# Scratch-slot numbering for the first RMS norm, and matmul order and flags in the compression MLP's PSUM accumulation

A Trainium2 kernel in Tile, reviewed for correctness before it was run.

## The reference

~~~python
import jax, jax.numpy as jnp
from jax import lax
import numpy as np
D_MODEL = 2048
BATCH = 1
SEQ = 256
DEPTH = 1
D_MIX = 2 * D_MODEL
D_ATTN = D_MODEL // 1
D_SSM = D_MIX - D_ATTN
N_HEADS = 16
HEAD_DIM = D_ATTN // N_HEADS
N_KV_HEADS = 4
Q_PER_KV = N_HEADS // N_KV_HEADS
KV_DIM = N_KV_HEADS * HEAD_DIM
CMP_LEN = 32
CMP_STRIDE = 16
CMP_HIDDEN = 256
SEL_BLOCK = 64
N_SEL = 16
WINDOW = 512
Q_BLOCK = 128
SSM_HEAD_DIM = 64
SSM_HEADS = D_SSM // SSM_HEAD_DIM
SSM_GROUPS = 4
SSM_STATE = 128
SSM_CONV = 4
SSM_CHUNK = 256
D_CONV_CH = D_SSM + 2 * SSM_GROUPS * SSM_STATE
D_FF = 5632
FFN_CONV = 3
IN_SIZES = (D_SSM, D_CONV_CH, SSM_HEADS, D_ATTN, KV_DIM, KV_DIM, KV_DIM, KV_DIM, KV_DIM, KV_DIM, 3 * N_HEADS)
D_IN = D_SSM + D_CONV_CH + SSM_HEADS + D_ATTN + 6 * KV_DIM + 3 * N_HEADS
NORM_EPS = 1e-6
NEG_INF = -1e30
FORCE_SCORE = 1e4
kernel_name = 'hymba_ssd_nsa_convffn_block'
def rms_norm(x, w):
    xf = x.astype(jnp.float32)
    y = xf * lax.rsqrt(jnp.mean(xf * xf, axis=-1, keepdims=True) + NORM_EPS)
    return (y * w.astype(jnp.float32)).astype(x.dtype)
def masked_softmax(s, mask):
    p = jax.nn.softmax(jnp.where(mask, s, NEG_INF), axis=-1)
    return jnp.where(mask, p, 0.0)
def causal_depthwise_conv(u, w, b):
    k, c = w.shape
    y = lax.conv_general_dilated(u, w[:, None, :].astype(u.dtype), window_strides=(1,),
                                 padding=[(k - 1, 0)], dimension_numbers=('NWC', 'WIO', 'NWC'),
                                 feature_group_count=c)
    return y + b.astype(u.dtype)
def alibi_slopes(n):
    return 2.0 ** (-8.0 * jnp.arange(1, n + 1, dtype=jnp.float32) / n)
def ssd_chunked(xs, dt, a_log, d_skip, b_mat, c_mat):
    bsz, L = xs.shape[:2]
    G, R, P, N, Q = SSM_GROUPS, SSM_HEADS // SSM_GROUPS, SSM_HEAD_DIM, SSM_STATE, SSM_CHUNK
    n_chunks = -(-L // Q)
    pad = n_chunks * Q - L
    pad_l = lambda u: jnp.pad(u, [(0, 0), (0, pad)] + [(0, 0)] * (u.ndim - 2))
    f32 = jnp.float32
    x = pad_l(xs).reshape(bsz, n_chunks, Q, G, R, P).astype(f32)
    dtc = pad_l(dt).reshape(bsz, n_chunks, Q, G, R)
    bc = pad_l(b_mat).reshape(bsz, n_chunks, Q, G, N).astype(f32)
    cc = pad_l(c_mat).reshape(bsz, n_chunks, Q, G, N).astype(f32)
    A = -jnp.exp(a_log.astype(f32)).reshape(G, R)
    a = (dtc * A).transpose(0, 1, 3, 4, 2)
    a_cum = jnp.cumsum(a, axis=-1)
    causal = jnp.tril(jnp.ones((Q, Q), dtype=bool))
    decay_in = jnp.exp(jnp.where(causal, a_cum[..., :, None] - a_cum[..., None, :], NEG_INF))
    xdt = x * dtc[..., None]
    cb = jnp.einsum('bclgn,bcsgn->bcgls', cc, bc)
    y_diag = jnp.einsum('bcgrls,bcsgrp->bclgrp', cb[:, :, :, None] * decay_in, xdt)
    decay_out = jnp.exp(a_cum[..., -1:] - a_cum).transpose(0, 1, 4, 2, 3)
    states = jnp.einsum('bclgn,bclgrp->bcgrpn', bc, xdt * decay_out[..., None])
    chunk_decay = jnp.exp(a_cum[..., -1])
    def step(h, inp):
        s_c, d_c = inp
        return h * d_c[..., None, None] + s_c, h
    h0 = jnp.zeros((bsz, G, R, P, N), f32)
    _, prev = lax.scan(step, h0, (jnp.moveaxis(states, 1, 0), jnp.moveaxis(chunk_decay, 1, 0)))
    prev = jnp.moveaxis(prev, 0, 1)
    decay_to = jnp.exp(a_cum).transpose(0, 1, 4, 2, 3)
    y_off = jnp.einsum('bclgn,bcgrpn->bclgrp', cc, prev) * decay_to[..., None]
    y = y_diag + y_off + x * d_skip.astype(f32).reshape(G, R)[:, :, None]
    return y.reshape(bsz, n_chunks * Q, G * R * P)[:, :L].astype(xs.dtype)
def compress_blocks(kv, pos, w1, w2):
    L = kv.shape[2]
    n_cmp = (L - CMP_LEN) // CMP_STRIDE + 1
    idx = jnp.arange(n_cmp)[:, None] * CMP_STRIDE + jnp.arange(CMP_LEN)[None, :]
    blk = kv[:, :, idx] + pos.astype(kv.dtype)
    flat = blk.reshape(blk.shape[:3] + (CMP_LEN * HEAD_DIM,))
    return jax.nn.gelu(flat @ w1) @ w2
def nsa_attention(q, kc_raw, vc_raw, ks, vs, kw, vw, gate_logits, pos_k, w1_k, w2_k, pos_v, w1_v, w2_v):
    f32 = jnp.float32
    bsz, L = q.shape[:2]
    G, R = N_KV_HEADS, Q_PER_KV
    qh = q.reshape(bsz, L, G, R, HEAD_DIM).transpose(0, 2, 3, 1, 4)
    to_g = lambda u: u.transpose(0, 2, 1, 3)
    kc = compress_blocks(to_g(kc_raw), pos_k, w1_k, w2_k)
    vc = compress_blocks(to_g(vc_raw), pos_v, w1_v, w2_v)
    n_cmp = kc.shape[2]
    n_blk = L // SEL_BLOCK
    n_sel = min(N_SEL, n_blk)
    ksb = to_g(ks).reshape(bsz, G, n_blk, SEL_BLOCK, HEAD_DIM)
    vsb = to_g(vs).reshape(bsz, G, n_blk, SEL_BLOCK, HEAD_DIM)
    win_pad = ((0, 0), (0, 0), (WINDOW, 0), (0, 0))
    kw_pad = jnp.pad(to_g(kw), win_pad)
    vw_pad = jnp.pad(to_g(vw), win_pad)
    slopes = alibi_slopes(N_HEADS).reshape(G, R)[None, :, :, None, None]
    scale = HEAD_DIM ** -0.5
    cmp_end = jnp.arange(n_cmp) * CMP_STRIDE + CMP_LEN - 1
    a_r, b_r = SEL_BLOCK // CMP_STRIDE, CMP_LEN // CMP_STRIDE
    jb = jnp.arange(n_blk)
    mn = (jnp.arange(a_r)[:, None] + jnp.arange(b_r)[None, :]).reshape(-1)
    imp_idx = a_r * (jb[:, None] + 1) - 1 - mn[None, :] + (b_r - 1)
    bi = jnp.arange(bsz)[:, None, None, None]
    gi = jnp.arange(G)[None, :, None, None]
    offs_sel = jnp.arange(SEL_BLOCK)
    offs_win = jnp.arange(Q_BLOCK + WINDOW) - WINDOW
    def scores(s, dist):
        return s.astype(f32) * scale - slopes * dist.astype(f32)
    def query_block(qb):
        t0 = qb * Q_BLOCK
        t = t0 + jnp.arange(Q_BLOCK)
        qblk = lax.dynamic_slice_in_dim(qh, t0, Q_BLOCK, axis=3)
        dist_c = t[:, None] - cmp_end[None, :]
        p_c = masked_softmax(scores(jnp.einsum('bgrqd,bgkd->bgrqk', qblk, kc), dist_c), dist_c >= 0)
        o_c = jnp.einsum('bgrqk,bgkd->bgrqd', p_c.astype(vc.dtype), vc)
        p_pad = jnp.pad(p_c.sum(axis=2), ((0, 0), (0, 0), (0, 0), (b_r - 1, b_r - 1)))
        imp = p_pad[..., imp_idx].sum(-1)
        jt = (t // SEL_BLOCK)[:, None]
        forced = (jb == 0) | (jb == jt) | (jb == jt - 1)
        imp = jnp.where(forced, FORCE_SCORE, jnp.where(jb <= jt, imp, -1.0))
        _, sel = lax.top_k(imp, n_sel)
        k_sel = ksb[bi, gi, sel].reshape(bsz, G, Q_BLOCK, n_sel * SEL_BLOCK, HEAD_DIM)
        v_sel = vsb[bi, gi, sel].reshape(bsz, G, Q_BLOCK, n_sel * SEL_BLOCK, HEAD_DIM)
        pos_sel = (sel[..., None] * SEL_BLOCK + offs_sel).reshape(bsz, G, Q_BLOCK, n_sel * SEL_BLOCK)
        dist_s = (t[:, None] - pos_sel)[:, :, None]
        p_s = masked_softmax(scores(jnp.einsum('bgrqd,bgqkd->bgrqk', qblk, k_sel), dist_s), dist_s >= 0)
        o_s = jnp.einsum('bgrqk,bgqkd->bgrqd', p_s.astype(v_sel.dtype), v_sel)
        k_win = lax.dynamic_slice_in_dim(kw_pad, t0, Q_BLOCK + WINDOW, axis=2)
        v_win = lax.dynamic_slice_in_dim(vw_pad, t0, Q_BLOCK + WINDOW, axis=2)
        pos_w = t0 + offs_win
        dist_w = t[:, None] - pos_w[None, :]
        valid_w = (dist_w >= 0) & (dist_w < WINDOW) & (pos_w[None, :] >= 0)
        p_w = masked_softmax(scores(jnp.einsum('bgrqd,bgkd->bgrqk', qblk, k_win), dist_w), valid_w)
        o_w = jnp.einsum('bgrqk,bgkd->bgrqd', p_w.astype(v_win.dtype), v_win)
        return o_c, o_s, o_w
    o_c, o_s, o_w = lax.map(query_block, jnp.arange(L // Q_BLOCK))
    merge = lambda o: o.transpose(1, 2, 3, 0, 4, 5).reshape(bsz, G, R, L, HEAD_DIM).astype(f32)
    g = jax.nn.sigmoid(gate_logits.astype(f32)).reshape(bsz, L, 3, G, R).transpose(2, 0, 3, 4, 1)[..., None]
    o = g[0] * merge(o_c) + g[1] * merge(o_s) + g[2] * merge(o_w)
    return o.transpose(0, 3, 1, 2, 4).reshape(bsz, L, N_HEADS * HEAD_DIM).astype(q.dtype)
def setup_inputs(seed: int = 0) -> dict:
    key = jax.random.key(seed)
    ks = jax.random.split(key, 24)
    nrm = lambda k, shape, s: jax.random.normal(k, shape, jnp.float32) * s
    gain = lambda k, shape: 1.0 + 0.02 * jax.random.normal(k, shape, jnp.float32)
    dt0 = jnp.exp(jax.random.uniform(ks[5], (DEPTH, SSM_HEADS), jnp.float32, np.log(1e-3), np.log(1e-1)))
    return {
        'x': nrm(ks[0], (BATCH, SEQ, D_MODEL), 1.0),
        'mix_norm_w': gain(ks[1], (DEPTH, D_MODEL)),
        'w_in': nrm(ks[2], (DEPTH, D_MODEL, D_IN), D_MODEL ** -0.5),
        'ssm_conv_w': nrm(ks[3], (DEPTH, SSM_CONV, D_CONV_CH), SSM_CONV ** -0.5),
        'ssm_conv_b': nrm(ks[4], (DEPTH, D_CONV_CH), 0.01),
        'ssm_dt_bias': dt0 + jnp.log(-jnp.expm1(-dt0)),
        'ssm_a_log': jnp.log(jax.random.uniform(ks[6], (DEPTH, SSM_HEADS), jnp.float32, 1.0, 16.0)),
        'ssm_d': 1.0 + 0.1 * jax.random.normal(ks[7], (DEPTH, SSM_HEADS), jnp.float32),
        'ssm_norm_w': gain(ks[8], (DEPTH, D_SSM)),
        'cmp_pos_k': nrm(ks[9], (DEPTH, CMP_LEN, HEAD_DIM), 0.1),
        'cmp_w1_k': nrm(ks[10], (DEPTH, CMP_LEN * HEAD_DIM, CMP_HIDDEN), (CMP_LEN * HEAD_DIM) ** -0.5),
        'cmp_w2_k': nrm(ks[11], (DEPTH, CMP_HIDDEN, HEAD_DIM), CMP_HIDDEN ** -0.5),
        'cmp_pos_v': nrm(ks[12], (DEPTH, CMP_LEN, HEAD_DIM), 0.1),
        'cmp_w1_v': nrm(ks[13], (DEPTH, CMP_LEN * HEAD_DIM, CMP_HIDDEN), (CMP_LEN * HEAD_DIM) ** -0.5),
        'cmp_w2_v': nrm(ks[14], (DEPTH, CMP_HIDDEN, HEAD_DIM), CMP_HIDDEN ** -0.5),
        'attn_norm_w': gain(ks[15], (DEPTH, D_ATTN)),
        'w_out': nrm(ks[16], (DEPTH, D_MIX, D_MODEL), D_MIX ** -0.5),
        'ffn_norm_w': gain(ks[17], (DEPTH, D_MODEL)),
        'w_up': nrm(ks[18], (DEPTH, D_MODEL, 2 * D_FF), D_MODEL ** -0.5),
        'ffn_conv_w': nrm(ks[19], (DEPTH, FFN_CONV, 2 * D_FF), FFN_CONV ** -0.5),
        'ffn_conv_b': nrm(ks[20], (DEPTH, 2 * D_FF), 0.01),
        'w_down': nrm(ks[21], (DEPTH, D_FF, D_MODEL), D_FF ** -0.5),
        'final_norm_w': gain(ks[22], (D_MODEL,)),
    }
def reference(x, mix_norm_w, w_in, ssm_conv_w, ssm_conv_b, ssm_dt_bias, ssm_a_log, ssm_d, ssm_norm_w,
              cmp_pos_k, cmp_w1_k, cmp_w2_k, cmp_pos_v, cmp_w1_v, cmp_w2_v, attn_norm_w, w_out,
              ffn_norm_w, w_up, ffn_conv_w, ffn_conv_b, w_down, final_norm_w):
    bsz, L, _ = x.shape
    split_at = [int(v) for v in np.cumsum(IN_SIZES)[:-1]]
    kv_shape = lambda u: u.reshape(bsz, L, N_KV_HEADS, HEAD_DIM)
    for l in range(DEPTH):
        h = rms_norm(x, mix_norm_w[l])
        proj = h @ w_in[l]
        z, xbc, dt_raw, q, kc, vc, ksl, vsl, kwn, vwn, gl = jnp.split(proj, split_at, axis=-1)
        xbc = jax.nn.silu(causal_depthwise_conv(xbc, ssm_conv_w[l], ssm_conv_b[l]))
        xs, bm, cm = jnp.split(xbc, [D_SSM, D_SSM + SSM_GROUPS * SSM_STATE], axis=-1)
        dt = jax.nn.softplus(dt_raw.astype(jnp.float32) + ssm_dt_bias[l].astype(jnp.float32))
        y_ssm = ssd_chunked(xs.reshape(bsz, L, SSM_HEADS, SSM_HEAD_DIM), dt, ssm_a_log[l], ssm_d[l],
                            bm.reshape(bsz, L, SSM_GROUPS, SSM_STATE), cm.reshape(bsz, L, SSM_GROUPS, SSM_STATE))
        y_ssm = rms_norm(y_ssm * jax.nn.silu(z), ssm_norm_w[l])
        y_attn = nsa_attention(q.reshape(bsz, L, N_HEADS, HEAD_DIM), kv_shape(kc), kv_shape(vc),
                               kv_shape(ksl), kv_shape(vsl), kv_shape(kwn), kv_shape(vwn),
                               gl.reshape(bsz, L, 3, N_HEADS), cmp_pos_k[l], cmp_w1_k[l], cmp_w2_k[l],
                               cmp_pos_v[l], cmp_w1_v[l], cmp_w2_v[l])
        y_attn = rms_norm(y_attn, attn_norm_w[l])
        x = x + jnp.concatenate([y_attn, y_ssm], axis=-1) @ w_out[l]
        h = rms_norm(x, ffn_norm_w[l])
        u = causal_depthwise_conv(h @ w_up[l], ffn_conv_w[l], ffn_conv_b[l])
        gate, val = jnp.split(u, 2, axis=-1)
        x = x + (jax.nn.silu(gate) * val) @ w_down[l]
    return rms_norm(x, final_norm_w)
_drawn_inputs = setup_inputs
def setup_inputs(seed=0):
    import zlib
    import numpy as np
    out = dict(_drawn_inputs(seed))
    spreads = {}
    factors = {'ssm_conv_b': 7.616,
     'ssm_norm_w': 5.418,
     'cmp_pos_k': 8.0,
     'attn_norm_w': 5.035,
     'ffn_norm_w': 4.984,
     'ffn_conv_b': 8.0,
     'final_norm_w': 2.827}
    for name, (base, spread) in spreads.items():
        noise = np.random.default_rng([zlib.crc32(name.encode()), seed]).standard_normal(out[name].shape)
        drawn = base * np.exp(spread * noise) if base else spread * noise
        out[name] = __import__('jax').numpy.asarray(drawn.astype(out[name].dtype))
    for name, factor in factors.items():
        out[name] = (out[name] * factor).astype(out[name].dtype)
    return out
~~~

## The kernel before

This version deadlocked:

~~~text
DeadlockException: Deadlock detected!
Tile kcat0_2483 (needed by I-2484, InstMemset from kernel.py::452) is waiting for a slot of tag 'G20' of pool 'gp' (bufs=1); all of that tag's slots are held by mixw0_83.
Tile xsq_150 (needed by I-151, InstActivation from kernel.py::135) is waiting for a slot of tag 'G28' of pool 'gp' (bufs=1); all of that tag's slots are held by prow4_105.
Tile xsq_152 (needed by I-153, InstActivation from kernel.py::135) is waiting for a slot of tag 'G29' of pool 'gp' (bufs=1); all of that tag's slots are held by prow5_107.
Tile w2_3052 (needed by I-3053, InstDMACopy from kernel.py::477) is waiting for a slot of tag 'w2' (without tag= or offset=, a tile's tag is its name) of pool 'tmp' (bufs=1); all of that tag's slots are held by w2_2706.
Tile kcat1_2491 (needed by I-2492, InstMemset from kernel.py::452) is waiting for a slot of tag 'G21' of pool 'gp' (bufs=1); all of that tag's slots are held by mixw1_85.
Tile whi_327 (needed by I-329, InstActivation from kernel.py::58) is waiting for a slot of tag 'hi' of pool 'stage' (bufs=3); all of that tag's slots are held by whi_296, whi_300, whi_304.
Tile raw_392 (needed by I-393, InstDMACopy from kernel.py::189) is waiting for a slot of tag 'raw' (without tag= or offset=, a tile's tag is its name) of pool 'stage' (bufs=3); all of that tag's slots are held by raw_292, raw_294, raw_325.
If the tiles on a line above must be live at the same time, raise bufs= for their tag or give some of them another tag.
[cut]
~~~

~~~python
import math
from collections import deque
from contextlib import ExitStack
import concourse.bass as bass
import concourse.tile as tile
from concourse import mybir
from concourse.masks import make_identity
from concourse._compat import with_exitstack
F32 = mybir.dt.float32
F32R = mybir.dt.float32r
AF = mybir.ActivationFunctionType
ALU = mybir.AluOpType
AX = mybir.AxisListType
P = 128
D = 2048
L = 256
NT = 2
DFF = 5632
NK = D // P
NH = 16
NG = 4
NCMP = 15
NHID = 256
NSH = 32
EPS = 1e-6
NEG = -1e30
SCALE = 128 ** -0.5
C_Z, C_XS, C_B, C_C, C_DT, C_Q = 0, 2048, 4096, 4608, 5120, 5152
C_KC, C_VC, C_KS, C_VS, C_KW, C_VW, C_GL = 7200, 7712, 8224, 8736, 9248, 9760, 10272
@with_exitstack
def hymba_kernel(
    ctx: ExitStack,
    tc: tile.TileContext,
    x, mix_norm_w, w_in, ssm_conv_w, ssm_conv_b, ssm_dt_bias, ssm_a_log, ssm_d, ssm_norm_w,
    cmp_pos_k, cmp_w1_k, cmp_w2_k, cmp_pos_v, cmp_w1_v, cmp_w2_v, attn_norm_w, w_out,
    ffn_norm_w, w_up, ffn_conv_w, ffn_conv_b, w_down, final_norm_w, out,
):
    nc = tc.nc
    x, out = x[0], out[0]
    w_in, w_out, w_up, w_down = w_in[0], w_out[0], w_up[0], w_down[0]
    const = ctx.enter_context(tc.tile_pool(name="const", bufs=1))
    gp = ctx.enter_context(tc.tile_pool(name="gp", bufs=1))
    stage = ctx.enter_context(tc.tile_pool(name="stage", bufs=3))
    tmp = ctx.enter_context(tc.tile_pool(name="tmp", bufs=2))
    mmp = ctx.enter_context(tc.tile_pool(name="mmp", bufs=4, space=bass.MemoryType.PSUM))
    auxp = ctx.enter_context(tc.tile_pool(name="auxp", bufs=4, space=bass.MemoryType.PSUM))
    dram = ctx.enter_context(tc.tile_pool(name="dram", bufs=1, space=bass.MemoryType.DRAM))
    def big(slot, shape, dtype, name):
        return gp.tile(shape, dtype, tag=f"G{slot}", name=name)
    def mm_bank():
        return mmp.tile([P, 512], F32, tag="mm", name="mm")
    def aux_bank():
        return auxp.tile([P, 512], F32, tag="aux", name="aux")
    def t256(tag, bufs=2):
        return tmp.tile([P, L], F32, tag=tag, name=tag, bufs=bufs)
    V, A, T = nc.vector, nc.scalar, nc.tensor
    def split(hi, lo, src):
        A.activation(hi, src, AF.Copy)
        V.tensor_tensor(lo, src, hi.bitcast(F32), op=ALU.subtract)
    def split_scaled(hi, lo, src, col):
        A.activation(hi, src, AF.Copy, scale=col)
        V.scalar_tensor_tensor(lo, src, col, hi.bitcast(F32), op0=ALU.mult, op1=ALU.subtract)
    xin = []
    for t in range(NT):
        for hf in range(2):
            xt = big(16 + 2 * t + hf, [P, 1024], F32, f"x_{t}_{hf}")
            nc.sync.dma_start(xt, x[t * P:(t + 1) * P, hf * 1024:(hf + 1) * 1024])
            xin.append(xt)
    mixw = []
    for hf in range(2):
        mt = big(20 + hf, [P, 1024], F32, f"mixw{hf}")
        nc.sync.dma_start(mt, mix_norm_w[0, hf * 1024:(hf + 1) * 1024].partition_broadcast(P))
        mixw.append(mt)
    ident = const.tile([P, P], F32, name="ident")
    make_identity(nc, ident)
    prow_specs = []
    def prow(srcs):
        n = sum(s.shape[0] for s in srcs)
        pt = big(24 + len(prow_specs), [P, P], F32, f"prow{len(prow_specs)}")
        r = 0
        for s in srcs:
            A.dma_start(pt[r:r + s.shape[0], :], s)
            r += s.shape[0]
        prow_specs.append((pt, n))
    rows = lambda v: v.rearrange("(r c) -> r c", c=P)
    prow([ssm_conv_w[0].rearrange("j (r c) -> (j r) c", c=P), rows(ssm_conv_b[0])])
    prow([rows(ssm_norm_w[0]), rows(attn_norm_w[0]), rows(ffn_norm_w[0]), cmp_pos_k[0], cmp_pos_v[0]])
    for j in range(3):
        prow([rows(ffn_conv_w[0, j])])
    prow([rows(ffn_conv_b[0])])
    dtb = const.tile([NSH, 1], F32, name="dtb")
    A.dma_start(dtb, ssm_dt_bias.rearrange("o h -> h o"))
    nA = const.tile([NSH, 1], F32, name="nA")
    A.dma_start(nA, ssm_a_log.rearrange("o h -> h o"))
    drow = const.tile([P, NSH], F32, name="drow")
    A.dma_start(drow, ssm_d[0].partition_broadcast(P))
    tri = const.tile([P, P], F32, name="tri")
    nc.gpsimd.memset(tri, 1.0)
    nc.gpsimd.affine_select(tri, tri, pattern=[[1, P]], compare_op=ALU.is_ge, fill=0.0, base=0, channel_multiplier=-1)
    t31 = const.tile([P, 1], F32, name="t31")
    nc.gpsimd.memset(t31, 1.0)
    nc.gpsimd.affine_select(t31, t31, pattern=[[1, 1]], compare_op=ALU.is_ge, fill=0.0, base=-31, channel_multiplier=1)
    dm = []
    for t in range(NT):
        ns = t + 1
        d_ = const.tile([P, 16 + 256 * ns], F32, name=f"dm{t}")
        off = P * t
        for view, pat, base in ((d_[:, 0:16], [[16, 16]], 31 - off),
                                (d_[:, 16:].rearrange("p (s b k) -> p s b k", s=ns, b=2),
                                 [[P, ns], [0, 2], [1, P]], -off)):
            nc.gpsimd.iota(view, pattern=pat, base=base, channel_multiplier=-1, allow_small_or_imprecise_dtypes=True)
            nc.gpsimd.affine_select(view, view, pattern=[[-a, n] for a, n in pat], compare_op=ALU.is_ge,
                                    fill=NEG, base=-base, channel_multiplier=1)
        dm.append(d_)
    ones = const.tile([P, 1], F32, name="ones")
    nc.gpsimd.memset(ones, 1.0)
    def rsqrt_mean(ssq, n, name):
        v = const.tile([P, n], F32, name=f"{name}_v")
        r = const.tile([P, n], F32, name=f"{name}_r")
        q = const.tile([P, n], F32, name=f"{name}_q")
        V.tensor_scalar(v, ssq, 1.0 / D, EPS, op0=ALU.mult, op1=ALU.add)
        A.activation(q, v, AF.Sqrt)
        V.reciprocal(r, q)
        V.tensor_tensor(q, r, r, op=ALU.mult)
        V.tensor_tensor(q, q, v, op=ALU.mult)
        V.tensor_scalar(q, q, -0.5, 1.5, op0=ALU.mult, op1=ALU.add)
        V.tensor_tensor(r, r, q, op=ALU.mult)
        return r
    hc = [big(i, [P, 2, 2, L], F32R, f"hcat{i}") for i in range(8)]
    hcat = lambda k: hc[k // 2][:, k % 2]
    for t in range(NT):
        part = const.tile([P, 2], F32, name=f"xsq{t}")
        for hf in range(2):
            sq = big(28 + hf, [P, 1024], F32, "xsq")
            A.activation(sq, xin[2 * t + hf], AF.Square, accum_out=part[:, hf:hf + 1])
        tot = const.tile([P, 1], F32, name=f"xss{t}")
        V.tensor_tensor(tot, part[:, 0:1], part[:, 1:2], op=ALU.add)
        r0 = rsqrt_mean(tot, 1, f"r0{t}")
        for hf in range(2):
            xt = xin[2 * t + hf]
            V.scalar_tensor_tensor(xt, xt, r0, mixw[hf], op0=ALU.mult, op1=ALU.mult)
            for q in range(2):
                ps = aux_bank()
                for i in range(4):
                    c = q * 4 + i
                    T.transpose(ps[:, i * P:(i + 1) * P], xt[:, c * P:(c + 1) * P], ident)
                for j in range(2):
                    h_ = hc[hf * 4 + q * 2 + j]
                    src = ps[:, j * 256:(j + 1) * 256].rearrange("p (k t) -> p k t", k=2)
                    split(h_[:, :, 0, t * P:(t + 1) * P], h_[:, :, 1, t * P:(t + 1) * P], src)
    prm = const.tile([P, 584], F32, name="prm")
    o = 0
    for i in range(0, 6, 3):
        ps = aux_bank()
        c = 0
        for pt, n in prow_specs[i:i + 3]:
            T.transpose(ps[:, c:c + n], pt[:n, :], ident[:n, :n])
            c += n
        V.tensor_copy(prm[:, o:o + c], ps[:, :c])
        o += c
    O_CW, O_CB, O_SN, O_AN, O_FN, O_PK, O_PV, O_FW, O_FB = 0, 96, 120, 136, 152, 168, 200, 232, 496
    pcol = lambda i: prm[:, i:i + 1]
    dcol = const.tile([P, NK], F32, name="dcol")
    dv = drow.rearrange("p (j e) -> p j e", e=2)
    V.tensor_copy(dcol[0:64], dv[0:64, :, 0])
    V.tensor_copy(dcol[64:128], dv[64:128, :, 1])
    A.activation(nA, nA, AF.Exp)
    V.tensor_scalar(nA, nA, -1.0, None, op0=ALU.mult)
    steps = []
    aux = deque()
    def tick(n):
        while n > 0 and aux:
            try:
                next(aux[0])
                n -= 1
            except StopIteration:
                aux.popleft()
    def drain():
        while aux:
            tick(1)
    class Step:
        pass
    def add_chunk(pieces, nk, ncol, mm, post=None, ticks=2, pre=None):
        box = {}
        def load():
            raw = stage.tile([P, 2048], F32, tag="raw", name="raw")
            rv = raw[:, :nk * ncol].rearrange("p (k c) -> p k c", k=nk)
            for dst, src in pieces(rv):
                nc.sync.dma_start(dst, src)
            box["raw"] = rv
        kh = nk // 2
        for hf in range(2):
            s = Step()
            s.load = load if hf == 0 else None
            def prep(hf=hf, s=s):
                hi = stage.tile([P, 1024], F32R, tag="hi", name="whi")
                lo = stage.tile([P, 1024], F32R, tag="lo", name="wlo")
                hv = hi[:, :kh * ncol].rearrange("p (k c) -> p k c", k=kh)
                lv = lo[:, :kh * ncol].rearrange("p (k c) -> p k c", k=kh)
                split(hv, lv, box["raw"][:, hf * kh:(hf + 1) * kh, :])
                s.w = (hv, lv)
            s.prep = prep
            s.mm = lambda s=s, hf=hf: mm(hf, s.w)
            s.post = post if hf == 1 else None
            s.pre = pre if hf == 0 else None
            s.ticks = ticks
            steps.append(s)
    def chan_pair(src, k_of, evac, nk=NK, ticks=2, pre=None):
        st = {}
        for kk in range(0, nk, 8):
            def mm(hf, w, kk=kk):
                hv, lv = w
                if kk == 0 and hf == 0:
                    st["ps"] = [mm_bank(), mm_bank()]
                for kl in range(4):
                    k = kk + hf * 4 + kl
                    a = k_of(k)
                    for c in range(2):
                        T.matmul(st["ps"][c], hv[:, kl, c * P:(c + 1) * P], a, start=(k == 0), stop=False)
                    for c in range(2):
                        T.matmul(st["ps"][c][:, 256:512], lv[:, kl, c * P:(c + 1) * P], a[:, 0, :],
                                 start=False, stop=(k == nk - 1))
            def post():
                for c in range(2):
                    evac(c, st["ps"][c])
            add_chunk(lambda rv, kk=kk: [(rv, src[kk * P:(kk + 8) * P, :].rearrange("(k p) c -> p k c", p=P))],
                      8, 256, mm, post if kk + 8 == nk else None, ticks, pre if kk == 0 else None)
    def join(ps, scale=None, out_=None):
        rt = t256("rt")
        u = t256("u") if out_ is None else out_
        if scale is None:
            A.activation(rt, ps[:, 256:512], AF.Copy)
            V.tensor_tensor(u, ps[:, 0:256], rt, op=ALU.add)
        else:
            A.activation(rt, ps[:, 256:512], AF.Copy, scale=scale)
            V.scalar_tensor_tensor(u, ps[:, 0:256], scale, rt, op0=ALU.mult, op1=ALU.add)
        return u
    def tok_group(src, nk, act, evac, ticks=2):
        st = {}
        for kk in range(0, nk, 4):
            def mm(hf, w, kk=kk):
                hv, lv = w
                if kk == 0 and hf == 0:
                    st["ps"] = [mm_bank() for _ in range(NT)]
                for t in range(NT):
                    for kl in range(2):
                        k = kk + hf * 2 + kl
                        a = act(k)[:, :, t * P:(t + 1) * P]
                        T.matmul(st["ps"][t], a[:, 0], hv[:, kl], start=(k == 0), stop=False)
                        T.matmul(st["ps"][t], a[:, 0], lv[:, kl], start=False, stop=False)
                        T.matmul(st["ps"][t], a[:, 1], hv[:, kl], start=False, stop=(k == nk - 1))
            def post():
                for t in range(NT):
                    evac(t, st["ps"][t])
            add_chunk(lambda rv, kk=kk: [(rv, src[kk * P:(kk + 4) * P, :].rearrange("(k p) c -> p k c", p=P))],
                      4, 512, mm, post if kk + 4 >= nk else None, ticks)
    tokp = const.tile([P, NT, 112], F32, name="tokp")
    dt_tok = lambda t: tokp[:, t, 0:32]
    ac_tok = lambda t: tokp[:, t, 32:64]
    gates = tokp[:, :, 64:112]
    acum_d = dram.tile([NSH, L], F32, name="acum_d")
    def dt_softplus(t80):
        dw = big(31, [NSH, 4, L], F32, "dtw")
        xb, m, z2, p_ = (dw[:, i] for i in range(4))
        ow = big(32, [NSH, 2, L], F32, "dtw2")
        e, ones_r = ow[:, 0], ow[:, 1]
        V.memset(ones_r, 1.0)
        A.activation(xb, t80[0:32], AF.Identity, bias=dtb)
        V.tensor_scalar(m, xb, 0.0, None, op0=ALU.max)
        A.activation(e, xb, AF.Abs)
        yield
        A.activation(e, e, AF.Exp, scale=-1.0)
        V.tensor_scalar(z2, e, 2.0, None, op0=ALU.add)
        V.reciprocal(z2, z2)
        V.tensor_tensor(e, e, z2, op=ALU.mult)
        V.tensor_tensor(z2, e, e, op=ALU.mult)
        V.tensor_scalar(p_, z2, 1.0 / 17, None, op0=ALU.mult)
        yield
        for n in (15, 13, 11):
            V.scalar_tensor_tensor(p_, p_, 1.0 / n, z2, op0=ALU.add, op1=ALU.mult)
        yield
        for n in (9, 7, 5, 3):
            V.scalar_tensor_tensor(p_, p_, 1.0 / n, z2, op0=ALU.add, op1=ALU.mult)
        yield
        V.scalar_tensor_tensor(p_, p_, 1.0, e, op0=ALU.add, op1=ALU.mult)
        V.scalar_tensor_tensor(m, p_, 2.0, m, op0=ALU.mult, op1=ALU.add)
        V.tensor_scalar(xb, m, nA, None, op0=ALU.mult)
        V.tensor_tensor_scan(e, ones_r, xb, 0.0, op0=ALU.mult, op1=ALU.add)
        A.dma_start(acum_d, e)
        yield
        ps = aux_bank()
        for t in range(NT):
            b = t * 144
            sl = slice(t * P, (t + 1) * P)
            T.transpose(ps[:, b:b + 32], m[:, sl], ident[0:32, 0:32])
            T.transpose(ps[:, b + 32:b + 64], e[:, sl], ident[0:32, 0:32])
            T.transpose(ps[:, b + 64:b + 144], t80[0:80, sl], ident[0:80, 0:80])
        pv = ps[:, 0:288].rearrange("p (t c) -> p t c", t=2)
        V.tensor_copy(tokp[:, :, 0:64], pv[:, :, 0:64])
        A.activation(gates, pv[:, :, 96:144], AF.Exp, scale=-1.0)
        V.tensor_scalar(gates, gates, 1.0, None, op0=ALU.add)
        V.reciprocal(gates, gates)
        V.tensor_scalar(gates[:, 0, 0:16], gates[:, 0, 0:16], t31, None, op0=ALU.mult)
        yield
    dst = {}
    def dt_mm(hf, w):
        hv, lv = w
        if hf == 0:
            dst["ps"] = mm_bank()
        for kl in range(8):
            k = hf * 8 + kl
            T.matmul(dst["ps"][0:80], hv[:, kl], hcat(k), start=(k == 0), stop=False)
            T.matmul(dst["ps"][0:80, 256:512], lv[:, kl], hcat(k)[:, 0], start=False, stop=(k == NK - 1))
    def dt_post():
        ps = dst["ps"]
        rt, u = t256("rt"), big(33, [P, L], F32, "t80")
        A.activation(rt[0:80], ps[0:80, 256:512], AF.Copy)
        V.tensor_tensor(u[0:80], ps[0:80, 0:256], rt[0:80], op=ALU.add)
        aux.append(dt_softplus(u))
    add_chunk(lambda rv: [(rv[:, :, 0:32], w_in[:, C_DT:C_DT + 32].rearrange("(k p) c -> p k c", p=P)),
                          (rv[:, :, 32:80], w_in[:, C_GL:C_GL + 48].rearrange("(k p) c -> p k c", p=P))],
              16, 80, dt_mm, dt_post)
    def conv_ssm(ps, i):
        u = join(ps)
        acc = t256("acc")
        A.activation(acc, u, AF.Identity, bias=pcol(O_CB + i), scale=pcol(O_CW + 72 + i))
        for j in range(1, 4):
            V.scalar_tensor_tensor(acc[:, j:], u[:, :L - j], pcol(O_CW + (3 - j) * 24 + i), acc[:, j:],
                                   op0=ALU.mult, op1=ALU.add)
        return acc
    bc = [big(12 + g, [P, 2, 2, L], F32R, f"bc{g}") for g in range(NG)]
    cbt = [big(29 + i, [P, 2, 384], F32, f"cbt{i}") for i in range(2)]
    def cb_group(g):
        for st in range(2):
            ps = aux_bank()
            b_ = bc[g][:, 0, :, st * P:(st + 1) * P]
            T.matmul(ps, b_[:, 0], bc[g][:, 1], start=True, stop=False)
            T.matmul(ps[:, 256:512], b_[:, 1], bc[g][:, 1, 0], start=False, stop=True)
            rt = t256("rt")
            cv = cbt[g // 2][:, g % 2]
            n = L - st * P
            A.activation(rt[:, :n], ps[:, 256 + st * P:512], AF.Copy)
            V.tensor_tensor(cv[:, 256 * st:256 * st + n], ps[:, st * P:256], rt[:, :n], op=ALU.add)
            V.tensor_tensor(cv[:, 256 * st:256 * st + P], cv[:, 256 * st:256 * st + P], tri, op=ALU.mult)
            yield
    def bc_evac(which, g0):
        def evac(c, ps):
            g = g0 + c
            acc = conv_ssm(ps, 16 + which * 4 + g)
            A.activation(acc, acc, AF.Silu)
            split(bc[g][:, which, 0], bc[g][:, which, 1], acc)
            if which == 1:
                aux.append(cb_group(g))
        return evac
    for which, c0 in ((0, C_B), (1, C_C)):
        for pr in range(2):
            chan_pair(w_in[:, c0 + pr * 256:c0 + (pr + 1) * 256], hcat, bc_evac(which, pr * 2))
    xs = [big(8 + i, [P, 4, L], F32, f"xs{i}") for i in range(4)]
    xdt = []
    def make_xdt(i):
        xd = big(16 + i, [P, NT, 512], F32, f"xdt{i}")
        xdt.append(xd)
        for t in range(NT):
            ps = aux_bank()
            for j in range(4):
                T.transpose(ps[:, j * P:(j + 1) * P], xs[i][:, j, t * P:(t + 1) * P], ident)
            V.tensor_tensor(xd[:, t].rearrange("p (h e) -> p h e", e=64), ps.rearrange("p (h e) -> p h e", e=64),
                            dt_tok(t)[:, 8 * i:8 * i + 8].unsqueeze(2).to_broadcast([P, 8, 64]), op=ALU.mult)
            yield
    acq = {}
    def ssm_heads():
        em = {}
        for j in range(18):
            if j < 16:
                if j % 2 == 0:
                    ac = big(24 + (j // 2) % 2, [P, 4, L], F32, "acq")
                    A.dma_start(ac, acum_d[2 * j:2 * j + 4, :].partition_broadcast(P))
                    acq[j // 2] = ac
                e = big(26 + j % 3, [P, 2, 384], F32, "em")
                em[j] = e
                yield
                for i in range(2):
                    h = 2 * j + i
                    src = acq[j // 2][:, h % 4]
                    V.tensor_scalar(e[:, i, 0:256], src, ac_tok(0)[:, h:h + 1], 0.0, op0=ALU.subtract, op1=ALU.min)
                    V.tensor_scalar(e[:, i, 256:384], src[:, 128:256], ac_tok(1)[:, h:h + 1], 0.0,
                                    op0=ALU.subtract, op1=ALU.min)
                A.activation(e, e, AF.Exp)
            if 1 <= j < 17:
                e = em[j - 1]
                g = (j - 1) // 4
                V.tensor_tensor(e, e, cbt[g // 2][:, g % 2].unsqueeze(1).to_broadcast([P, 2, 384]), op=ALU.mult)
            yield
            if j >= 2:
                jj = j - 2
                e = em.pop(jj)
                ps = aux_bank()
                xd = xdt[jj // 4]
                for i in range(2):
                    cs = slice(((2 * jj + i) % 8) * 64, ((2 * jj + i) % 8) * 64 + 64)
                    po = ps[64 * i:64 * i + 64]
                    T.matmul(po[:, 0:256], xd[:, 0, cs], e[:, i, 0:256], start=True, stop=False)
                    T.matmul(po[:, 128:256], xd[:, 1, cs], e[:, i, 256:384], start=False, stop=True)
                xv = xs[jj // 4][:, jj % 4]
                V.scalar_tensor_tensor(xv, xv, pcol_d(jj), ps[:, 0:256], op0=ALU.mult, op1=ALU.add)
                yield
    pcol_d = lambda j: dcol[:, j:j + 1]
    def xs_evac(pr):
        def evac(c, ps):
            i = pr * 2 + c
            acc = conv_ssm(ps, i)
            A.activation(xs[i // 4][:, i % 4], acc, AF.Silu)
            if i % 4 == 3:
                aux.append(make_xdt(i // 4))
            if i == 15:
                aux.append(ssm_heads())
        return evac
    for pr in range(8):
        chan_pair(w_in[:, C_XS + pr * 256:C_XS + (pr + 1) * 256], hcat, xs_evac(pr))
    kcv = [None, None]
    kcat = [None] * NG
    vv = {}
    vcmp = []
    def kc_evac(which, g0):
        def evac(c, ps):
            g = g0 + c
            if g == 0:
                kcv[which] = big(31 + which, [P, NG, L], F32, f"kcv{which}")
            join(ps, out_=kcv[which][:, g])
            if g == 3 and which == 0:
                aux.append(blocks(0))
        return evac
    blk = [None] * 4
    def blocks(which):
        pos = O_PK if which == 0 else O_PV
        kv = kcv[which].rearrange("p g (m b) -> p b g m", b=16)
        for qd in range(4):
            bt = big(12 + qd, [P, 8, 2, 60], F32R, f"blk{which}{qd}")
            blk[qd] = bt
            bf = tmp.tile([P, 512], F32, tag="w512", name="blkf", bufs=1)[:, 0:480].rearrange("p (b r) -> p b r", b=8)
            a, b0 = qd // 2, (qd % 2) * 8
            V.tensor_tensor(bf.rearrange("p b (g m) -> p b g m", g=NG), kv[:, b0:b0 + 8, :, a:a + NCMP],
                            prm[:, pos + qd * 8:pos + qd * 8 + 8].unsqueeze(2).unsqueeze(3)
                            .to_broadcast([P, 8, NG, NCMP]), op=ALU.add)
            split(bt[:, :, 0], bt[:, :, 1], bf)
            yield
    def kx_evac(b, g0):
        def evac(c, ps):
            g = g0 + c
            if kcat[g] is None:
                kt = big(20 + g, [P, 2, 528], F32R, f"kcat{g}")
                V.memset(kt[:, :, 15:16].bitcast(F32), 0.0)
                kcat[g] = kt
            u = join(ps).rearrange("p (s k) -> p s k", s=2)
            dv_ = [kcat[g][:, hl, 16:528].rearrange("p (s b k) -> p s b k", s=2, b=2)[:, :, b] for hl in range(2)]
            split(dv_[0], dv_[1], u)
        return evac
    def cmp_job(which, w1, ticks):
        st = {}
        w1v = w1[0].rearrange("(o d) c -> d o c", d=P)
        for qd in range(4):
            def mm(hf, w, qd=qd):
                hv, lv = w
                if qd == 0 and hf == 0:
                    st["ps"] = mm_bank()
                for i in range(4):
                    pos = qd * 8 + hf * 4 + i
                    b_ = blk[qd][:, hf * 4 + i]
                    T.matmul(st["ps"][0:120, 0:256], b_, hv[:, i], start=(pos == 0), stop=False)
                    T.matmul(st["ps"][0:60, 0:256], b_[:, 0], lv[:, i], start=False, stop=(pos == 31))
            def post():
                aux.append(cmp_tail(which, st["ps"]))
            add_chunk(lambda rv, qd=qd: [(rv, w1v[:, qd * 8:qd * 8 + 8, :])], 8, 256, mm,
                      post if qd == 3 else None, ticks)
    def cmp_tail(which, ps1):
        w2 = tmp.tile([P, 2, P], F32, tag="w2", name="w2", bufs=1)
        A.dma_start(w2, (cmp_w2_k if which == 0 else cmp_w2_v)[0].rearrange("(j p) c -> p j c", p=P))
        h1 = t256("u")
        A.activation(h1[0:120], ps1[0:120, 0:256], AF.Copy)
        yield
        ps = aux_bank()
        for j in range(2):
            T.transpose(ps[:, j * 120:(j + 1) * 120], h1[0:120, j * P:(j + 1) * P], ident[0:120, 0:120])
        pv = ps[:, 0:240].rearrange("p (j s r) -> p j s r", j=2, s=2)
        rt = t256("rt")[:, 0:120].rearrange("p (j r) -> p j r", j=2)
        hg = t256("acc")[:, 0:120].rearrange("p (j r) -> p j r", j=2)
        A.activation(rt, pv[:, :, 1], AF.Copy)
        V.tensor_tensor(rt, pv[:, :, 0], rt, op=ALU.add)
        A.activation(hg, rt, AF.Gelu_apprx_tanh)
        yield
        ps = aux_bank()
        if which == 0:
            for j in range(2):
                T.matmul(ps[:, 0:60], w2[:, j], hg[:, j], start=(j == 0), stop=(j == 1))
            kcmp = t256("u")[:, 0:60]
            V.tensor_copy(kcmp, ps[:, 0:60])
            yield
            for g in range(NG):
                split(kcat[g][:, 0, 0:NCMP], kcat[g][:, 1, 0:NCMP], kcmp[:, g * NCMP:(g + 1) * NCMP])
            yield
        else:
            for g in range(NG):
                for j in range(2):
                    T.matmul(ps[0:NCMP, g * P:(g + 1) * P], hg[:, j, g * NCMP:(g + 1) * NCMP], w2[:, j],
                             start=(j == 0), stop=(j == 1))
            vt = big(33, [P, 2, 512], F32R, "vcmp")
            split(vt[0:NCMP, 0], vt[0:NCMP, 1], ps[0:NCMP])
            vcmp.append(vt)
            yield
    def kw_first():
        drain()
    for which, c0 in ((0, C_KC), (1, C_VC)):
        for pr in range(2):
            chan_pair(w_in[:, c0 + pr * 256:c0 + (pr + 1) * 256], hcat, kc_evac(which, pr * 2))
    for pr in range(2):
        chan_pair(w_in[:, C_KS + pr * 256:C_KS + (pr + 1) * 256], hcat, kx_evac(0, pr * 2), pre=drain if pr == 0 else None)
    cmp_job(0, cmp_w1_k, 2)
    def queue_v_blocks():
        drain()
        aux.append(blocks(1))
    for pr in range(2):
        chan_pair(w_in[:, C_KW + pr * 256:C_KW + (pr + 1) * 256], hcat, kx_evac(1, pr * 2),
                  pre=queue_v_blocks if pr == 0 else drain)
    steps[-1].drain_after = True
    cmp_job(1, cmp_w1_v, 2)
    def v_evac(b):
        def evac(t, ps):
            if b == 0 and t == 0:
                drain()
            vt = big(16 + 2 * b + t, [P, 2, 512], F32R, f"v{b}{t}")
            split(vt[:, 0], vt[:, 1], ps)
            vv[b, t] = vt
        return evac
    for b, c0 in ((0, C_VS), (1, C_VW)):
        tok_group(w_in[:, c0:c0 + 512], NK, hcat, v_evac(b))
    qp = {}
    scored = set()
    yat = [None] * NG
    asq = [None]
    def attention(g):
        q = [qp[2 * g], qp[2 * g + 1]]
        p0 = big(29, [P, 4, 272], F32, "p0")
        p1 = [big(27 + i, [P, 2, 528], F32, f"p1{i}") for i in range(2)]
        nm = [tmp.tile([P, 4, 3], F32, tag=f"nm{t}", name=f"nm{t}", bufs=1) for t in range(NT)]
        sm = [tmp.tile([P, 4, 3], F32, tag=f"sm{t}", name=f"sm{t}", bufs=1) for t in range(NT)]
        slope = [2.0 ** (-0.5 * (4 * g + h + 1)) for h in range(4)]
        def scores(t, h):
            qh = q[h // 2][:, h % 2, :, t * P:(t + 1) * P]
            dstp = p0[:, h] if t == 0 else p1[h // 2][:, h % 2]
            for lo_, n in ((0, 272), (272, 256))[:t + 1]:
                ps = aux_bank()
                kh, kl = kcat[g][:, 0, lo_:lo_ + n], kcat[g][:, 1, lo_:lo_ + n]
                T.matmul(ps[:, :n], qh[:, 0], kh, start=True, stop=False)
                T.matmul(ps[:, :n], qh[:, 0], kl, start=False, stop=False)
                T.matmul(ps[:, :n], qh[:, 1], kh, start=False, stop=True)
                V.scalar_tensor_tensor(dstp[:, lo_:lo_ + n], dm[t][:, lo_:lo_ + n], slope[h], ps[:, :n],
                                       op0=ALU.mult, op1=ALU.add)
        def stats(t, pt, hs):
            n = len(hs)
            o_ = nm[t][:, hs[0]:hs[0] + n]
            V.tensor_reduce(o_[:, :, 0], pt[:, :, 0:16], axis=AX.X, op=ALU.max, negate=True)
            if t == 0:
                V.tensor_reduce(o_[:, :, 1:3], pt[:, :, 16:272].rearrange("p h (b k) -> p h b k", b=2),
                                axis=AX.X, op=ALU.max, negate=True)
            else:
                for i in range(n):
                    V.tensor_reduce(o_[:, i, 1:3], pt[:, i, 16:528].rearrange("p (s b k) -> p b s k", s=2, b=2),
                                    axis=AX.XY, op=ALU.max, negate=True)
        def exps(t, h):
            pt = p0[:, h] if t == 0 else p1[h // 2][:, h % 2]
            for b in range(3):
                if b == 0:
                    v_ = pt[:, 0:16]
                elif t == 0:
                    v_ = pt[:, 16 + (b - 1) * P:16 + b * P]
                else:
                    v_ = pt[:, 16:528].rearrange("p (s b k) -> p s b k", s=2, b=2)[:, :, b - 1]
                A.activation(v_, v_, AF.Exp, bias=nm[t][:, h, b:b + 1], accum_out=sm[t][:, h, b:b + 1])
        def norm(t, pt, hs):
            n = len(hs)
            f = sm[t][:, hs[0]:hs[0] + n]
            h0 = 4 * g + hs[0]
            V.reciprocal(f, f)
            V.tensor_tensor(f, f, gates[:, t].rearrange("p (b h) -> p h b", b=3)[:, h0:h0 + n], op=ALU.mult)
            V.tensor_tensor(pt[:, :, 0:16], pt[:, :, 0:16], f[:, :, 0:1].to_broadcast([P, n, 16]), op=ALU.mult)
            if t == 0:
                v_ = pt[:, :, 16:272].rearrange("p h (b k) -> p h b k", b=2)
                V.tensor_tensor(v_, v_, f[:, :, 1:3].unsqueeze(3).to_broadcast([P, n, 2, P]), op=ALU.mult)
            else:
                for i in range(n):
                    v_ = pt[:, i, 16:528].rearrange("p (s b k) -> p s b k", s=2, b=2)
                    V.tensor_tensor(v_, v_, f[:, i, 1:3].unsqueeze(1).unsqueeze(3).to_broadcast([P, 2, 2, P]),
                                    op=ALU.mult)
        ptn = [0]
        def trans(t, blk_):
            lo_, n = (0, NCMP) if blk_ == 0 else (16 + (blk_ - 1) * P, P)
            ps = aux_bank()
            for h in range(4):
                pt = p0[:, h] if t == 0 else p1[h // 2][:, h % 2]
                T.transpose(ps[0:n, h * P:(h + 1) * P], pt[:, lo_:lo_ + n], ident)
            r = big(30 + ptn[0] % 3, [P, 2, 512], F32R, "pt")
            ptn[0] += 1
            split(r[0:n, 0], r[0:n, 1], ps[0:n])
            return r, n
        def pv(po, t, blk_, r, n, last):
            if blk_ == 0:
                vt = vcmp[0]
            else:
                vt = vv[(blk_ - 1) % 2, (blk_ - 1) // 2]
            vh, vl = vt[0:n, 0, g * P:(g + 1) * P], vt[0:n, 1, g * P:(g + 1) * P]
            T.matmul(po, vh, r[0:n, 0], start=(blk_ == 0), stop=False)
            T.matmul(po, vl, r[0:n, 0], start=False, stop=False)
            T.matmul(po, vh, r[0:n, 1], start=False, stop=last)
        def finish(po, t):
            pov = po.rearrange("p (h q) -> p h q", h=4)
            A.activation(yat[g][:, :, t * P:(t + 1) * P], pov, AF.Copy)
            sq = tmp.tile([P, 512], F32, tag="w512", name="asqt", bufs=1)
            A.activation(sq, po, AF.Square)
            acc = asq[0][:, t * P:(t + 1) * P]
            sv = sq.rearrange("p (h q) -> p q h", h=4)
            if g == 0:
                V.tensor_reduce(acc, sv, axis=AX.X, op=ALU.add)
            else:
                rd = t256("acc")[:, 0:P]
                V.tensor_reduce(rd, sv, axis=AX.X, op=ALU.add)
                V.tensor_tensor(acc, acc, rd, op=ALU.add)
        for h in range(4):
            scores(0, h)
            yield
        stats(0, p0, range(4))
        for h in range(4):
            scores(1, h)
            exps(0, h)
            if h == 3:
                scored.add(g)
            yield
        norm(0, p0, range(4))
        stats(1, p1[0], [0, 1])
        yield
        exps(1, 0)
        stats(1, p1[1], [2, 3])
        yield
        exps(1, 1)
        yield
        norm(1, p1[0], [0, 1])
        if g == 0:
            asq[0] = t256("asq", 1)
        yat[g] = big(12 + g, [P, 4, L], F32, f"yat{g}")
        a0 = trans(0, 0)
        exps(1, 2)
        yield
        a1 = trans(0, 1)
        exps(1, 3)
        yield
        po = aux_bank()
        a2 = trans(0, 2)
        norm(1, p1[1], [2, 3])
        pv(po, 0, 0, *a0, False)
        yield
        pv(po, 0, 1, *a1, False)
        prev = trans(1, 0)
        yield
        pv(po, 0, 2, *a2, True)
        finish(po, 0)
        po = aux_bank()
        for b in range(1, 5):
            nxt = trans(1, b)
            pv(po, 1, b - 1, *prev, False)
            prev = nxt
            yield
        pv(po, 1, 4, *prev, True)
        finish(po, 1)
        yield
    def q_evac(pr):
        def evac(c, ps):
            if c == 0:
                if pr >= 3:
                    while (pr - 3) // 2 not in scored:
                        tick(1)
                qp[pr] = big(24 + pr % 3, [P, 2, 2, L], F32R, "qp")
            u = join(ps, scale=SCALE)
            split(qp[pr][:, c, 0], qp[pr][:, c, 1], u)
            if pr % 2 == 1 and c == 1:
                aux.append(attention(pr // 2))
        return evac
    for pr in range(8):
        chan_pair(w_in[:, C_Q + pr * 256:C_Q + (pr + 1) * 256], hcat, q_evac(pr))
    ssq = [None]
    def z_evac(pr):
        def evac(c, ps):
            i = pr * 2 + c
            u = join(ps)
            s_ = t256("acc")
            A.activation(s_, u, AF.Silu)
            y = xs[i // 4][:, i % 4]
            V.tensor_tensor(y, y, s_, op=ALU.mult)
            if i == 0:
                ssq[0] = t256("bc1", 1)
                A.activation(ssq[0], y, AF.Square)
            else:
                A.activation(s_, y, AF.Square)
                V.tensor_tensor(ssq[0], ssq[0], s_, op=ALU.add)
        return evac
    for pr in range(8):
        chan_pair(w_in[:, C_Z + pr * 256:C_Z + (pr + 1) * 256], hcat, z_evac(pr))
    ys = [None] * 16
    ycat = lambda k: ys[k // 2][:, k % 2]
    rr = {}
    def token_rsqrt(sq, name):
        ps = aux_bank()
        for t in range(NT):
            T.matmul(ps[:, t:t + 1], sq(t), ones[:, 0:1], start=True, stop=True)
        return rsqrt_mean(ps[:, 0:2], 2, name)
    def split_attn():
        rr["a"] = token_rsqrt(lambda t: asq[0][:, t * P:(t + 1) * P], "ra")
        yield
        for k in range(16):
            if k % 2 == 0:
                ys[k // 2] = big(16 + k // 2, [P, 2, 2, L], F32R, f"ya{k}")
            split_scaled(ycat(k)[:, 0], ycat(k)[:, 1], yat[k // 4][:, k % 4], pcol(O_AN + k))
            if k % 2 == 1:
                yield
    def split_ssm():
        for k in range(16):
            if k % 2 == 0:
                ys[8 + k // 2] = big(24 + k // 2, [P, 2, 2, L], F32R, f"ys{k}")
            split_scaled(ycat(16 + k)[:, 0], ycat(16 + k)[:, 1], xs[k // 4][:, k % 4], pcol(O_SN + k))
            if k % 2 == 1:
                yield
        rr["s"] = token_rsqrt(lambda t: ssq[0][:, t * P:(t + 1) * P], "rs")
        yield
    x1 = [None] * 4
    xsq = const.tile([P, NT, 4], F32, name="xsqs")
    hc2 = [None] * 8
    hcat2 = lambda k: hc2[k // 2][:, k % 2]
    def transpose_x1(c):
        for kk in range(4):
            k = 4 * c + kk
            if k % 2 == 0:
                hc2[k // 2] = big(k // 2, [P, 2, 2, L], F32R, f"hcatf{k}")
            ps = aux_bank()
            for t in range(NT):
                T.transpose(ps[:, t * P:(t + 1) * P], x1[c][:, t, kk * P:(kk + 1) * P], ident)
            split_scaled(hcat2(k)[:, 0], hcat2(k)[:, 1], ps[:, 0:256], pcol(O_FN + k))
            yield
    def wout_evac(c, part):
        def evac(t, ps):
            sl = x1[c][:, t]
            V.scalar_tensor_tensor(sl, ps, rr[part][:, t:t + 1], sl, op0=ALU.mult, op1=ALU.add)
            if part == "s":
                jk = tmp.tile([P, 512], F32, tag="w512", name="junk", bufs=1)
                A.activation(jk, sl, AF.Square, accum_out=xsq[:, t, c:c + 1])
                if t == 1:
                    aux.append(transpose_x1(c))
                    if c == 3:
                        drain()
                        aux.append(make_r2())
        return evac
    r2bc = [None]
    def make_r2():
        tot = const.tile([P, NT], F32, name="x1ss")
        V.tensor_reduce(tot, xsq, axis=AX.X, op=ALU.add)
        r2 = rsqrt_mean(tot, NT, "r2")
        yield
        ps = aux_bank()
        for t in range(NT):
            T.matmul(ps[:, t * P:(t + 1) * P], r2[:, t:t + 1].to_broadcast([P, P]), ident, start=True, stop=True)
        r2bc[0] = t256("bc1", 1)
        V.tensor_copy(r2bc[0], ps[:, 0:256])
        yield
    n_before = len(steps)
    for c in range(4):
        for part, r0_ in (("a", 0), ("s", D)):
            tok_group(w_out[r0_:r0_ + D, c * 512:(c + 1) * 512], NK,
                      (lambda k: ycat(k)) if part == "a" else (lambda k: ycat(16 + k)), wout_evac(c, part))
    def start_wout():
        drain()
        aux.append(split_attn())
        drain()
        aux.append(split_ssm())
    steps[n_before].pre = start_wout
    def load_x(c):
        def f():
            x1[c] = big(12 + c, [P, NT, 512], F32, f"x1_{c}")
            for t in range(NT):
                nc.sync.dma_start(x1[c][:, t], x[t * P:(t + 1) * P, c * 512:(c + 1) * 512])
        return f
    for c in range(4):
        steps[n_before + 16 * c + 1].pre = load_x(c)
    steps[n_before + 7].drain_after = True
    acts = [None] * 22
    act_slots = [8, 9, 10, 11] + list(range(16, 34))
    acat = lambda k: acts[k // 2][:, k % 2]
    gl_ = {}
    def conv_ffn(ps, i, out_):
        u = join(ps)
        V.tensor_tensor(u, u, r2bc[0], op=ALU.mult)
        A.activation(out_, u, AF.Identity, bias=pcol(O_FB + i), scale=pcol(O_FW + 176 + i))
        for j in range(1, 3):
            V.scalar_tensor_tensor(out_[:, j:], u[:, :L - j], pcol(O_FW + (2 - j) * 88 + i), out_[:, j:],
                                   op0=ALU.mult, op1=ALU.add)
    def gate_evac(pr):
        def evac(c, ps):
            if c == 0:
                drain()
            g_ = t256("gate", 2)
            conv_ffn(ps, pr * 2 + c, g_)
            A.activation(g_, g_, AF.Silu)
            gl_[c] = g_
        return evac
    def val_evac(pr):
        def evac(c, ps):
            k = pr * 2 + c
            acc = t256("acc")
            conv_ffn(ps, 44 + k, acc)
            V.tensor_tensor(acc, acc, gl_[c], op=ALU.mult)
            if c == 0:
                acts[pr] = big(act_slots[pr], [P, 2, 2, L], F32R, f"act{pr}")
            split(acat(k)[:, 0], acat(k)[:, 1], acc)
        return evac
    for pr in range(22):
        chan_pair(w_up[:, pr * 256:(pr + 1) * 256], hcat2, gate_evac(pr))
        chan_pair(w_up[:, DFF + pr * 256:DFF + (pr + 1) * 256], hcat2, val_evac(pr))
    fsq = const.tile([P, NT, 4], F32, name="fsq")
    fnw = []
    def load_fnw():
        for hf in range(2):
            ft = big(hf, [P, 1024], F32, f"fnw{hf}")
            nc.sync.dma_start(ft, final_norm_w[hf * 1024:(hf + 1) * 1024].partition_broadcast(P))
            fnw.append(ft)
    def weighted(c, t):
        sl = x1[c][:, t]
        V.tensor_tensor(sl, sl, fnw[c // 2][:, (c % 2) * 512:(c % 2) * 512 + 512], op=ALU.mult)
    def down_evac(c):
        def evac(t, ps):
            sl = x1[c][:, t]
            V.tensor_tensor(sl, ps, sl, op=ALU.add)
            jk = tmp.tile([P, 512], F32, tag="w512", name="junk", bufs=1)
            A.activation(jk, sl, AF.Square, accum_out=fsq[:, t, c:c + 1])
            weighted(c, t)
        return evac
    n_down = len(steps)
    for c in range(4):
        tok_group(w_down[:, c * 512:(c + 1) * 512], 44, acat, down_evac(c))
    steps[n_down + 2].pre = load_fnw
    AHEAD, LOADS = 2, 5
    n = len(steps)
    li = pi = 0
    for i in range(n):
        while li < n and li <= i + LOADS:
            if steps[li].load:
                steps[li].load()
            li += 1
        while pi < n and pi <= i + AHEAD:
            steps[pi].prep()
            pi += 1
        s = steps[i]
        if s.pre:
            s.pre()
        s.mm()
        if s.post:
            s.post()
        tick(s.ticks)
        if getattr(s, "drain_after", False):
            drain()
    ftot = const.tile([P, NT], F32, name="ftot")
    V.tensor_reduce(ftot, fsq, axis=AX.X, op=ALU.add)
    rf = rsqrt_mean(ftot, NT, "rf")
    for t in range(NT):
        for c in range(4):
            sl = x1[c][:, t]
            if c % 2 == 0:
                A.activation(sl, sl, AF.Copy, scale=rf[:, t:t + 1])
            else:
                V.tensor_scalar(sl, sl, rf[:, t:t + 1], None, op0=ALU.mult)
            nc.sync.dma_start(out[t * P:(t + 1) * P, c * 512:(c + 1) * 512], sl)
_INS = ['x', 'mix_norm_w', 'w_in', 'ssm_conv_w', 'ssm_conv_b', 'ssm_dt_bias', 'ssm_a_log', 'ssm_d', 'ssm_norm_w',
        'cmp_pos_k', 'cmp_w1_k', 'cmp_w2_k', 'cmp_pos_v', 'cmp_w1_v', 'cmp_w2_v', 'attn_norm_w', 'w_out',
        'ffn_norm_w', 'w_up', 'ffn_conv_w', 'ffn_conv_b', 'w_down', 'final_norm_w']
_OUTS = [((1, 256, 2048), 'float32')]
def kernel(**inputs):
    import numpy as _np
    import concourse.bacc as _bacc
    import concourse.tile as _tile
    from concourse import mybir as _mybir
    from concourse.bass_utils import run_bass_kernel_spmd as _run
    nc = _bacc.Bacc("TRN2", target_bir_lowering=False, num_devices=1)
    arrays, args = {}, []
    for name in _INS:
        a = _np.ascontiguousarray(inputs[name])
        arrays[f"in_{name}_dram"] = a
        args.append(nc.dram_tensor(f"in_{name}_dram", a.shape, _mybir.dt.from_np(a.dtype), kind="ExternalInput").ap())
    for i, (shape, dtype) in enumerate(_OUTS):
        dt = _mybir.dt.from_np(_np.dtype(dtype))
        args.append(nc.dram_tensor(f"out_{i}_dram", shape, dt, kind="ExternalOutput").ap())
    with _tile.TileContext(nc) as tc:
        hymba_kernel(tc, *args)
    r = _run(nc, [arrays], core_ids=[0])
    got = tuple(r.results[0][f"out_{i}_dram"] for i in range(len(_OUTS)))
    return got[0]
~~~

## The change

The kernel runs one hybrid SSD / sparse-attention / conv-FFN block, using split hi/lo float32r matmuls and 34 hand-numbered SBUF slots that later phases reuse. The edit moves the throwaway output of the first norm's squaring pass to slots G30 and G31, away from the parameter rows that are still waiting to be transposed. It also reorders the compression matmuls, so that the full 120-row matmul both opens and closes the PSUM accumulation group and the 60-row correction falls in between.

~~~diff
--- before.py
+++ after.py
@@ -130,9 +130,9 @@
     hcat = lambda k: hc[k // 2][:, k % 2]
     for t in range(NT):
         part = const.tile([P, 2], F32, name=f"xsq{t}")
         for hf in range(2):
-            sq = big(28 + hf, [P, 1024], F32, "xsq")
+            sq = big(30 + hf, [P, 1024], F32, "xsq")
             A.activation(sq, xin[2 * t + hf], AF.Square, accum_out=part[:, hf:hf + 1])
         tot = const.tile([P, 1], F32, name=f"xss{t}")
         V.tensor_tensor(tot, part[:, 0:1], part[:, 1:2], op=ALU.add)
         r0 = rsqrt_mean(tot, 1, f"r0{t}")
@@ -465,10 +465,13 @@
                     st["ps"] = mm_bank()
                 for i in range(4):
                     pos = qd * 8 + hf * 4 + i
                     b_ = blk[qd][:, hf * 4 + i]
-                    T.matmul(st["ps"][0:120, 0:256], b_, hv[:, i], start=(pos == 0), stop=False)
-                    T.matmul(st["ps"][0:60, 0:256], b_[:, 0], lv[:, i], start=False, stop=(pos == 31))
+                    if pos == 0:
+                        T.matmul(st["ps"][0:120, 0:256], b_, hv[:, i], start=True, stop=False)
+                    T.matmul(st["ps"][0:60, 0:256], b_[:, 0], lv[:, i], start=False, stop=False)
+                    if pos > 0:
+                        T.matmul(st["ps"][0:120, 0:256], b_, hv[:, i], start=False, stop=(pos == 31))
             def post():
                 aux.append(cmp_tail(which, st["ps"]))
             add_chunk(lambda rv, qd=qd: [(rv, w1v[:, qd * 8:qd * 8 + 8, :])], 8, 256, mm,
                       post if qd == 3 else None, ticks)
~~~

## The check

The check is the build for the chip, then a run in the instruction-level simulator with its race detector on. The run must end, and the outputs must be finite and agree with the reference within bounds. The ways it can end:

A. it passes
B. a data race: two accesses to the same memory (SBUF, PSUM or DRAM) that nothing orders, a PSUM bank conflict among them
C. a semaphore race: a wait that different increments can meet, or an increment or clear that is not ordered with a wait and can change what the wait sees
D. deadlock or hang: instructions wait on each other for ever, whether the build finds the cycle, the simulator stops, or the run times out
E. NaN or inf turns up in an output or on the way
F. wrong values: finite, but they differ from the reference by more than the check allows
G. a read of memory that was never written or still holds another tile's data, or an access out of bounds
H. the build refuses the kernel: no space, an operand or instruction that the hardware rules do not allow, or a check of the builder such as low-precision accumulation
I. the chip stops the program with an error

## The review, before the run

**Setup deadlock (old cause).** `prow` fills G24–G29, and those rows are read only by the `prm` transposes. Those transposes take `aux` banks after all the x transposes, which need `r0` and hence `xsq`. With `xsq` on G28/G29 that was a cycle. With `big(30 + hf, ...)`, G30 next holds `cbt1` and G31 next holds `dtw`, both written much later, so the cycle is gone. The `kcat0`/`mixw0`, `w2`, `hi` and `raw` lines of the old message fit work queued behind that block.

**Remaining slots, in traced order.** If live tiles per tag never exceed bufs in program order, that order is itself a valid schedule.
- G12–15: `bc` ends with `cb_group` (steps 13–18). `blk0` is written at the step 66 drain and read through step 81. `blk1` is written at 82–83 and read through 97. `yat` follows, then `x1` from step 179, after the drained `split_attn`.
- G16–19: `xin`, `xdt` (ends at the step 66 drain), `v`, `ya`, acts.
- G20–23: `mixw` (G20, G21 only), `kcat`, `ya`, acts.
- G24–26: `prow`, `acq`/`em`, then `qp` in rotation. The loop `while (pr - 3) // 2 not in scored` guards each reuse: pr 3 and 4 need group 0, 5 and 6 need group 1, 7 needs group 2.
- G27–29: `prow`, then `em` on 27/28 and `cbt0` on 29, then `p1`/`p0`.
- G30–32: `xsq`, `cbt1`, `dtw`, `dtw2`, `kcv`, then `pt`. Each `pt` is consumed before its third successor.
- G0–7: `hcat` ends with z at step 177; `hcatf` is written from step 193. `fnw` comes two steps into the down projection.
- G8–11: `xs` ends in `split_ssm`, before `act0`.

**Stage and tmp.** At odd step i=2m+1, chunk m+3 is loaded; chunk m was fully prepped at i−2, so three `raw` are live. Prep i+2 takes the `hi`/`lo` pair freed by the matmul of i−1. In `cmp_tail`, `h1` and `hg` cross yields, but no evacuation falls between (steps 81–82 and 97–98).

**PSUM.** `mm` 4 plus `aux` 4 is eight banks. `po` plus transient transpose or score banks stays below four. Live `mm` banks never exceed three, including `ps1` until `cmp_tail` reads it.

**Compression accumulation.** At pos 0 the 120-row matmul starts and the 60-row one adds. For pos 1–31 the 60-row matmul adds first, then the 120-row one, with `stop=(pos == 31)`. Every product is issued once. The Trainium skill's PSUM page says a start clears bits over the bank and the written quadrants; a 120-row start covers all four, so the 60-row adds land on set bits. Elsewhere (`chan_pair`, `cb_group`, `dt_mm`) the closing matmul covers the same partitions and bank as the opener, though only some columns.

**Space.** gp is about 140,300 B, stage 49,152, tmp about 13,600 and const about 8,600. That is about 211,600 B against about 212,800 usable. It is tight but unchanged by the edit.

**Uninitialised reads.** `kcat` column 15 is memset, and `dm` fills it with NEG. Columns 0–14 come from `cmp_tail(0)`. `prm` receives 320+264=584 columns. `vcmp` and the block 0 `pt` are read on 15 rows only.

**Numerics.** With L=256 all four selection blocks are chosen and the window covers everything, so plain causal masks suffice. Fully masked compression rows give exp(0)=1, sum 16, then a gate zeroed by `t31`. One SSD chunk means no carried state. Conv taps, ALiBi sign and column offsets match the reference. Hi/lo products drop only lo·lo.

**Ordering.** `acum_d` is a DRAM tile, so Tile orders its write before the broadcast reads. No DVE instruction takes two PSUM inputs.

**Least trust.** `V.memset(kt[:, :, 15:16].bitcast(F32), 0.0)` feeds a float32r matmul from a plain fp32 write, which a strict builder could refuse. The thin SBUF margin comes next. Scheduling of the earlier version stopped on slots rather than on space, which argues against the thin margin as a cause of refusal.

Chances: A 0.71, B 0.02, C 0.01, D 0.08, E 0.02, F 0.06, G 0.03, H 0.06, I 0.01.

Forecast: A.

## The result

The version passed the check.

## Why

**Setup squares.** The old deadlock decides here. In code order the holders come first: `prow` fills `big(24 + len(prow_specs), ...)`, so `prow4` sits on G28 and `prow5` on G29. The waiters come next: `xsq`, then on G28 and G29. The last readers of the holders, `T.transpose(ps[:, c:c + n], pt[:n, :], ident[:n, :n])`, come after both.

Those readers take the ninth and tenth tiles of tag `aux`, and the first eight go to the transposes of `xt`. Tiles of one tag are first written in code order, and the `xt` transposes need `r0`, which needs the sums made while writing `xsq`. So `xsq` waited for `prow4`/`prow5`, and their release waited for `xsq`.

With `big(30 + hf, ...)` the squares land on G30 and G31, which nothing has held before. The second token tile reuses them after its predecessor's one instruction. `cbt1` and `dtw` are first written after the setup. `big(29 + hf, ...)` would still meet `prow5` on G29 (not run).

**Other lines of the old message.** `mixw0` and `mixw1` are read by the scaling that needs `r0`, so `kcat0` and `kcat1` stood behind the same cycle. The `hi`, `raw` and `w2` waits fit matmuls stalled for lack of `hcat`. The message is cut, but the pass shows that no other cycle remained.

**Compression sums.** At `pos == 0` the 120-row matmul runs first with `start=True`. By the Trainium skill's page on PSUM, that clears the written-bits of the bank over all four quadrants and sets those of its columns. The 60-row product then adds.

For later positions the two matmuls swap, and the 120-row one closes with `stop=(pos == 31)`. Swapping at `pos == 0` as well would let the start overwrite the first 60-row product. Starting on the 60-row matmul would leave quadrants 2 and 3 uncleared (neither run).

**Rotating `qp`.** `while (pr - 3) // 2 not in scored` puts the last score matmuls on a slot before its next tenant in code. At two ticks per step and 20 yields per group, pr 7 arrives after exactly eight ticks of group 2, which is the tick that marks it scored. The margin is zero, but the loop would make up any shortfall.

**Space.** `xsq` is 4096 bytes per partition, and G30 and G31 already had that size, so the pool did not grow.

**Not settled.** Both edits were run together. The earlier version stopped in scheduling, so nothing shows whether the old `stop` on 60 of 120 rows would have failed. `chan_pair` and `cb_group` close on part of the columns and this run accepted that; closing on part of the partitions is a different case and was not run.

## On a chip

The code depends on the float32r rounding in the hi/lo split and on the activation tables, and no run of this kernel on a chip is shown. For the moved `stop`, the Trainium skill's page on PSUM reports that the last-matmul flag has no observable effect on trn2 silicon, so that half of the edit should change only the order in which products are added.

## The review in hindsight

The forecast was right. The deciding step was placing the readers of `prow` behind the `xt` transposes through the `aux` tag: "With `xsq` on G28/G29 that was a cycle". It then checked the later tenants of G30 and G31 instead of stopping at the first free number.

The rule that a program order with no tag over its `bufs` is itself a valid schedule turned the remaining deadlock question into a list of lifetimes. The step numbers in that list hold when counted again.

The place it trusted least, the plain fp32 memset of `kcat` column 15 ahead of float32r matmuls, was accepted by the build and the run. Its remark that other groups close on only some columns was also borne out.

One thing was left unsaid: the two edits are independent, and only the slot edit answers the message shown. It showed the new matmul order correct without saying that the old one had never reached the simulator.

## What to carry to other kernels

When scratch is moved between hand-numbered slots, list the earlier tenant of the new slot with its last reader in code order, and follow what that reader itself waits for, including the order of first writes within a shared PSUM tag. In a deadlock message, look for the line whose holder is read only by code behind the waiter; other lines may be queued behind it. When matmuls of different heights share one accumulation group, let the start cover every row and come before any partial-height product, because on trn2 a start overwrites what it covers and clears written-bits only in the quadrants it writes.
